# Matmul kernel: residual ring and x slots merged into one SBUF tensor, last residual group moved into a freed x slot, half-group load semaphores, loads and stores reordered, start-up casts redistributed

A Trainium2 kernel in Tile, reviewed for correctness before it was run.

## The reference

~~~python
import numpy as np
def setup_inputs():
    batch, m, k, n = 16, 512, 1024, 768
    return {
        "x": np.random.randn(batch, m, k).astype(np.float32),
        "weight": np.random.randn(k, n).astype(np.float32),
        "bias": np.random.randn(n).astype(np.float32),
        "residual": np.random.randn(batch, m, n).astype(np.float32),
    }
def reference(x: np.ndarray, weight: np.ndarray, bias: np.ndarray,
              residual: np.ndarray) -> np.ndarray:
    return (np.matmul(x, weight) + bias + residual).astype(np.float32)
import numpy as _np_drawn
_drawn = setup_inputs
def setup_inputs():
    _np_drawn.random.seed(127224572)
    return _drawn()
~~~

## The kernel before

This version passed the check below.

~~~python
from contextlib import ExitStack
import concourse.bass as bass
import concourse.tile as tile
from concourse import mybir
from concourse._compat import with_exitstack
FP32 = mybir.dt.float32
BF16 = mybir.dt.bfloat16
U32 = mybir.dt.uint32
P = 128
Q = 32
G = 8
B = 4
ORDER = ("x0a w0 w1 bias x0b r0a x1a r0b x1b r1 x2 r2 x3 r3 x4 st0 st1 r4 x5 r5 x6 st2 x7 "
         "r6 st3 st4 r7 st5 st6 st7a st7b st7c").split()
PARTS = {"": (0, 8), "a": (0, 4), "b": (4, 8)}
LAST_PARTS = {"a": (0, 4), "b": (4, 6), "c": (6, 8)}
@with_exitstack
def kernel_body(
    ctx: ExitStack,
    tc: tile.TileContext,
    x: bass.AP,
    weight: bass.AP,
    bias: bass.AP,
    residual: bass.AP,
    out: bass.AP,
):
    nc = tc.nc
    with tc.tile_critical(name="all", no_gpsimd_drain=True), ExitStack() as es:
        emit(nc, es, x, weight, bias, residual, out)
def emit(nc, es, x, weight, bias, residual, out):
    x2d = x.flatten_outer_dims()
    res2d = residual.flatten_outer_dims()
    out2d = out.flatten_outer_dims()
    M, K = x2d.shape
    N = weight.shape[1]
    R = K // P
    KQ = K // 4
    n_sub = M // P
    n_grp = n_sub // G
    n_bat = n_sub // B
    chunks = [(0, 512), (512, N - 512)]
    sp, act, dve, pool, pe = nc.sync, nc.scalar, nc.vector, nc.gpsimd, nc.tensor
    def sbuf(name, shape, dtype):
        return es.enter_context(nc.sbuf_tensor(name, shape, dtype))
    x_sb = sbuf("x_sb", [P, 2, G * K], FP32)
    ring = sbuf("ring", [P, 4, G, N], FP32)
    w_sb = sbuf("w_sb", [P, R, N], BF16)
    bias_rows = sbuf("bias_rows", [P, N], FP32)
    bias_bc = sbuf("bias_bc", [P, N], FP32)
    xb = sbuf("xb", [P, 4, B, R // 2, Q, 2], BF16)
    tq = sbuf("tq", [P, 2, B, R // 2, Q], U32)
    xt = sbuf("xt", [P, 2, B, R // 2, P], U32)
    po = es.enter_context(nc.psum_tensor("po", [P, 4, 1024], FP32))
    sems = {}
    def sem(name):
        if name not in sems:
            sems[name] = es.enter_context(nc.semaphore(name))
        return sems[name]
    def wait(eng, name, value):
        eng.wait_ge(sem(name), value)
    class Rising:
        def __init__(self, eng, name, first, step):
            self.eng, self.name, self.step = eng, name, step
            self.reg = eng.alloc_register(f"r_{name}")
            eng.reg_mov(self.reg, first)
        def wait(self):
            self.eng.wait_ge(sem(self.name), self.reg)
            self.eng.reg_add(self.reg, self.reg, self.step)
    class Fixed:
        def __init__(self, eng, name, first, step):
            self.eng, self.name, self.next, self.step = eng, name, first, step
        def wait(self):
            if self.next > 0:
                self.eng.wait_ge(sem(self.name), self.next)
            self.next += self.step
    EV0 = 2
    def group(ap, g):
        return ap[g * G * P:(g + 1) * G * P, :].rearrange("(p j) k -> p j k", p=P)
    def x_tile(s):
        sl = x_sb[:, s] if isinstance(s, int) else x_sb[:, bass.ds(s, 1)].rearrange("p o k -> p (o k)")
        return sl.rearrange("p (j k) -> p j k", k=K)
    def r_tile(s):
        return ring[:, s] if isinstance(s, int) else ring[:, bass.ds(s, 1)].rearrange(
            "p o j n -> p (o j) n")
    w_stage = ring[:, 3].rearrange("p j n -> p (j n)").rearrange("p (r n) -> p r n", n=N)
    w_rows = weight.rearrange("(p r) n -> p r n", p=P)
    def x_quarter(s, half, q):
        return x_tile(s)[:, half * B:(half + 1) * B, q * KQ:(q + 1) * KQ].rearrange(
            "p t (a j r) -> p t j a r", j=R // 2, r=2)
    def xb_words(q):
        return xb[:, q].rearrange("p t j a r -> p (t j a r)").bitcast(U32).rearrange(
            "p (t j a) -> p t j a", t=B, j=R // 2)
    def cast_w(eng, k):
        copy = eng.copy if eng is act else eng.tensor_copy
        copy(out=w_sb[:, k, :], in_=w_stage[:, k, :]).then_inc(sem("wc"), 1)
    def cast_x(s, half, q):
        act.copy(out=xb[:, q], in_=x_quarter(s, half, q)).then_inc(sem("cast"), 1)
    def move_blocks(half, q):
        for m in range(P // Q):
            act.copy(out=xt[q * Q:(q + 1) * Q, half, :, :, m * Q:(m + 1) * Q],
                     in_=tq[m * Q:(m + 1) * Q, q]).then_inc(sem("mv"), 1)
    def act_batch(s, half, tm, tqs, pt):
        for q in range(4):
            if q >= 2:
                tm.wait()
            cast_x(s, half, q)
        for q in (0, 1):
            if q == 0:
                pt.wait()
            tqs.wait()
            move_blocks(half, q)
    act.addr_align(128, max_nops=0)
    wait(act, "x0a", 16)
    for q in (0, 2, 3):
        cast_x(0, 0, q)
    tm, tqs, pt = Fixed(act, "tm", 1, 1), Fixed(act, "tq", 1, 1), Fixed(act, "pt", -B, B)
    for q in (0, 1):
        tqs.wait()
        move_blocks(0, q)
    pt.wait()
    wait(act, "w0", 16)
    cast_w(act, 3)
    wait(act, "w1", 16)
    cast_w(act, 7)
    for b, name in ((1, "x0b"), (2, "x1a"), (3, "x1b")):
        wait(act, name, 16)
        act_batch(b // 2 % 2, b % 2, tm, tqs, pt)
    xs = Rising(act, "x", 16, 16)
    tm, tqs, pt = Rising(act, "tm", 7, 1), Rising(act, "tq", 9, 1), Rising(act, "pt", 3 * B, B)
    with act.Fori(2, n_grp) as g:
        xs.wait()
        for half in (0, 1):
            act_batch(g % 2, half, tm, tqs, pt)
    def transpose_blocks(q):
        dve.transpose(out=tq[:, q], in_=xb_words(q)).then_inc(sem("tq"), 1)
    def transpose_and_move(half, q):
        words = xb_words(q)
        for m in range(P // Q):
            ins = dve.transpose(out=xt[q * Q:(q + 1) * Q, half, :, :, m * Q:(m + 1) * Q],
                                in_=words[m * Q:(m + 1) * Q])
        ins.then_inc(sem("tm"), 1)
    def evacuate(s, j, n, pt):
        pt.wait()
        rt = r_tile(s)[:, j:j + n, :]
        dve.tensor_add(out=rt, in0=po[:, j % 4:j % 4 + n, :N], in1=rt).then_inc(sem("ev"), 1)
    dve.addr_align(128, max_nops=0)
    dve.memset(bias_rows[:], 0.0).then_inc(sem("ev"), EV0)
    wait(dve, "x0a", 16)
    dve.tensor_copy(out=xb[:, 1], in_=x_quarter(0, 0, 1)).then_inc(sem("vcast"), 1)
    cast, pt = Fixed(dve, "cast", 1, 1), Fixed(dve, "pt", 2, 2)
    cast.wait()
    transpose_blocks(0)
    wait(dve, "vcast", 1)
    transpose_blocks(1)
    for q in (2, 3):
        cast.wait()
        transpose_and_move(0, q)
    wait(dve, "w1", 16)
    for k in (4, 5, 6):
        cast_w(dve, k)
    wait(dve, "bias", 16)
    dve.stream_shuffle(out=bias_bc[:], in_=bias_rows[:], mask=[0] * 32).then_inc(sem("bb"), 1)
    for q in (0, 1):
        cast.wait()
        transpose_blocks(q)
    cast.wait()
    transpose_and_move(1, 2)
    wait(dve, "r0a", 16)
    evacuate(0, 0, 2, pt)
    cast.wait()
    transpose_and_move(1, 3)
    cast, pt, rs = Rising(dve, "cast", 8, 1), Rising(dve, "pt", 4, 2), Rising(dve, "r", 16, 16)
    with dve.Fori(1, n_grp) as g:
        for half in (0, 1):
            for q in (0, 1):
                cast.wait()
                transpose_blocks(q)
            evacuate((g + 3) % 4, 2 + 4 * half, 2, pt)
            cast.wait()
            transpose_and_move(half, 2)
            if half:
                dve.wait_ge(sem("r"), rs.reg)
            else:
                rs.wait()
            evacuate(g % 4 if half else (g + 3) % 4, 0 if half else 4, 2, pt)
            cast.wait()
            transpose_and_move(half, 3)
    pt = Fixed(dve, "pt", n_sub - 4, 2)
    last = (n_grp - 1) % 4
    evacuate(last, 2, 2, pt)
    evacuate(last, 4, 2, pt)
    wait(dve, "add", 29)
    pt = Fixed(dve, "pt", n_sub - 1, 1)
    evacuate(last, 6, 1, pt)
    evacuate(last, 7, 1, pt)
    ev_end = EV0 + n_sub // 2 + 1
    wait(pool, "w0", 16)
    for k in (0, 1, 2):
        cast_w(pool, k)
    wait(pool, "bb", 1)
    def add_bias(t):
        g, j = divmod(t, G)
        rt = r_tile(g % 4)[:, j:j + 2, :]
        pool.tensor_add(out=rt, in0=rt,
                        in1=bias_bc[:, None, :].to_broadcast((P, 2, N))).then_inc(sem("add"), 1)
    adds = 0
    added = {}
    for t in range(0, n_sub - 2, 2):
        wait(pool, "ev", EV0 + t // 2 + 1)
        add_bias(t)
        adds += 1
        added[t + 1] = adds
        if t == n_sub - G - 2:
            wait(pool, "r", 16 * n_grp)
            add_bias(n_sub - 2)
            adds += 1
            assert adds == 29
    stores = []
    r_loads = 0
    for name in ORDER:
        into = name
        if name == "bias":
            wait(sp, "ev", EV0)
            src, dst = bias[None, :].to_broadcast((P // Q, N)), bias_rows[0:P:Q, :]
        elif name[0] == "w":
            k0 = int(name[1]) * (R // 2)
            src, dst = w_rows[:, k0:k0 + R // 2, :], w_stage[:, k0:k0 + R // 2, :]
        elif name[0] == "x":
            g, (j0, j1) = int(name[1]), PARTS[name[2:]]
            if g > 1:
                into = "x"
                wait(sp, "cast", 8 * (g - 1) - 1)
            if g > 2:
                wait(sp, "x", 16 * (g - 2))
            src, dst = group(x2d, g)[:, j0:j1, :], x_tile(g % 2)[:, j0:j1, :]
        elif name[0] == "r":
            g, (j0, j1) = int(name[1]), PARTS[name[2:]]
            if name != "r0a":
                into = "r"
                if r_loads:
                    wait(sp, "r", 16 * r_loads)
                r_loads += 1
            if g == 3:
                wait(sp, "wc", R)
            elif g > 3:
                wait(sp, f"st{g - 4}", 16)
            src, dst = group(res2d, g)[:, j0:j1, :], r_tile(g % 4)[:, j0:j1, :]
        else:
            g = int(name[2])
            j0, j1 = (LAST_PARTS if g == n_grp - 1 else PARTS)[name[3:]]
            end = g * G + j1
            if end == n_sub:
                wait(sp, "ev", ev_end)
            else:
                wait(sp, "add", added[end - 1])
            src, dst = r_tile(g % 4)[:, j0:j1, :], group(out2d, g)[:, j0:j1, :]
            stores.append(name)
        sp.dma_start(out=dst, in_=src).then_inc(sem(into), 16)
    for name in stores:
        wait(sp, name, 16)
    wait(pe, "wc", R)
    mv, tm, ev = Rising(pe, "mv", 8, 8), Rising(pe, "tm", 2, 2), Rising(pe, "ev", 1, 1)
    with pe.Fori(0, n_bat) as b:
        mv.wait()
        tm.wait()
        for i in range(B):
            if i % 2 == 0:
                ev.wait()
            words = xt[:, bass.ds(b % 2, 1), i].rearrange("p o j m -> p (o j) m").bitcast(
                BF16).rearrange("p j (m r) -> p j r m", r=2)
            for k in range(R):
                lhsT = words[:, k // 2, k % 2, :]
                for c, (n0, nl) in enumerate(chunks):
                    dst, rhs = po[:, i, n0:n0 + nl], w_sb[:, k, n0:n0 + nl]
                    if c == 0:
                        ins = pe.matmul(dst, lhsT=lhsT, rhs=rhs, start=(k == 0), stop=(k == R - 1))
                    else:
                        ins = pe.add_instruction(mybir.InstMatmult(
                            name=nc.get_next_instruction_name(),
                            ins=[pe.lower_ap(rhs), pe.lower_ap(lhsT, for_matmul_weights=True)],
                            outs=[pe.lower_ap(dst)],
                            start_tensor_calc=(k == 0),
                            stop_tensor_calc=(k == R - 1),
                            tile_size=(P, P), tile_position=(0, 0), ldweights=False))
            ins.then_inc(sem("pt"), 1)
_INS = ['x', 'weight', 'bias', 'residual']
_OUTS = [((16, 512, 768), 'float32')]
def kernel(**inputs):
    import numpy as _np
    import concourse.bacc as _bacc
    import concourse.tile as _tile
    from concourse import mybir as _mybir
    from concourse.bass_utils import run_bass_kernel_spmd as _run
    nc = _bacc.Bacc("TRN2", target_bir_lowering=False, num_devices=1)
    arrays, args = {}, []
    for name in _INS:
        a = _np.ascontiguousarray(inputs[name])
        if a.dtype.kind in "iu":
            a = a.astype(_np.int64)
        arrays[f"in_{name}_dram"] = a
        args.append(nc.dram_tensor(f"in_{name}_dram", a.shape, _mybir.dt.from_np(a.dtype), kind="ExternalInput").ap())
    for i, (shape, dtype) in enumerate(_OUTS):
        dt = _mybir.dt.from_np(_np.dtype(dtype))
        args.append(nc.dram_tensor(f"out_{i}_dram", shape, dt, kind="ExternalOutput").ap())
    with _tile.TileContext(nc) as tc:
        kernel_body(tc, *args)
    r = _run(nc, [arrays], core_ids=[0])
    got = tuple(r.results[0][f"out_{i}_dram"] for i in range(len(_OUTS)))
    return got[0]
~~~

## The change

The change lets the last residual group load without waiting for a ring slot to be stored, by placing the ring and both x slots in one tensor and giving group 7 the x slot that x6 has left. Early x and residual groups arrive in halves on separate semaphores (`xa`/`xb`, `ra`/`rb`), so the ScalarE loop can start at group 1. Whole-group loads signal the first-half semaphore by DMA, and the Sync engine advances the second-half count itself. The first x and weight casts are also spread over ScalarE, VectorE and GpSimd to shorten the start.

~~~diff
--- before.py
+++ after.py
@@ -9,10 +9,10 @@
 P = 128
 Q = 32
 G = 8
 B = 4
-ORDER = ("x0a w0 w1 bias x0b r0a x1a r0b x1b r1 x2 r2 x3 r3 x4 st0 st1 r4 x5 r5 x6 st2 x7 "
-         "r6 st3 st4 r7 st5 st6 st7a st7b st7c").split()
+ORDER = ("x0a w0 w1 bias x0b r0a x1a r0b x1b r1a x2a r1b x2b r2 x3 r3 st0 x4 r4 x5 st1 x6 r5 "
+         "st2 x7 r6 st3 r7 st4 st5 st6 st7a st7b st7c").split()
 PARTS = {"": (0, 8), "a": (0, 4), "b": (4, 8)}
 LAST_PARTS = {"a": (0, 4), "b": (4, 6), "c": (6, 8)}
 @with_exitstack
 def kernel_body(
@@ -41,10 +41,11 @@
     chunks = [(0, 512), (512, N - 512)]
     sp, act, dve, pool, pe = nc.sync, nc.scalar, nc.vector, nc.gpsimd, nc.tensor
     def sbuf(name, shape, dtype):
         return es.enter_context(nc.sbuf_tensor(name, shape, dtype))
-    x_sb = sbuf("x_sb", [P, 2, G * K], FP32)
-    ring = sbuf("ring", [P, 4, G, N], FP32)
+    R_SLOT, X_SLOT = G * N, G * K
+    X1, X0 = 4 * R_SLOT, 4 * R_SLOT + X_SLOT
+    data = sbuf("data", [P, X0 + X_SLOT], FP32)
     w_sb = sbuf("w_sb", [P, R, N], BF16)
     bias_rows = sbuf("bias_rows", [P, N], FP32)
     bias_bc = sbuf("bias_bc", [P, N], FP32)
     xb = sbuf("xb", [P, 4, B, R // 2, Q, 2], BF16)
@@ -75,18 +76,20 @@
             self.next += self.step
     EV0 = 2
     def group(ap, g):
         return ap[g * G * P:(g + 1) * G * P, :].rearrange("(p j) k -> p j k", p=P)
-    def x_tile(s):
-        sl = x_sb[:, s] if isinstance(s, int) else x_sb[:, bass.ds(s, 1)].rearrange("p o k -> p (o k)")
-        return sl.rearrange("p (j k) -> p j k", k=K)
-    def r_tile(s):
-        return ring[:, s] if isinstance(s, int) else ring[:, bass.ds(s, 1)].rearrange(
-            "p o j n -> p (o j) n")
-    w_stage = ring[:, 3].rearrange("p j n -> p (j n)").rearrange("p (r n) -> p r n", n=N)
+    def span(start, size):
+        return data[:, start:start + size] if isinstance(start, int) else data[:, bass.ds(start, size)]
+    def x_rows(s, j, n):
+        return span(X0 + s * (X1 - X0) + j * K, n * K).rearrange("p (j k) -> p j k", k=K)
+    def r_home(g):
+        return (g % 4) * R_SLOT + ((g + 1) // n_grp) * (X0 - 3 * R_SLOT)
+    def r_rows(home, j, n):
+        return span(home + j * N, n * N).rearrange("p (j n) -> p j n", n=N)
+    w_stage = span(3 * R_SLOT, R * N).rearrange("p (r n) -> p r n", n=N)
     w_rows = weight.rearrange("(p r) n -> p r n", p=P)
     def x_quarter(s, half, q):
-        return x_tile(s)[:, half * B:(half + 1) * B, q * KQ:(q + 1) * KQ].rearrange(
+        return x_rows(s, half * B, B)[:, :, q * KQ:(q + 1) * KQ].rearrange(
             "p t (a j r) -> p t j a r", j=R // 2, r=2)
     def xb_words(q):
         return xb[:, q].rearrange("p t j a r -> p (t j a r)").bitcast(U32).rearrange(
             "p (t j a) -> p t j a", t=B, j=R // 2)
@@ -110,27 +113,24 @@
             tqs.wait()
             move_blocks(half, q)
     act.addr_align(128, max_nops=0)
     wait(act, "x0a", 16)
-    for q in (0, 2, 3):
+    for q in (1, 2):
         cast_x(0, 0, q)
     tm, tqs, pt = Fixed(act, "tm", 1, 1), Fixed(act, "tq", 1, 1), Fixed(act, "pt", -B, B)
+    pt.wait()
     for q in (0, 1):
         tqs.wait()
         move_blocks(0, q)
-    pt.wait()
-    wait(act, "w0", 16)
-    cast_w(act, 3)
     wait(act, "w1", 16)
     cast_w(act, 7)
-    for b, name in ((1, "x0b"), (2, "x1a"), (3, "x1b")):
-        wait(act, name, 16)
-        act_batch(b // 2 % 2, b % 2, tm, tqs, pt)
-    xs = Rising(act, "x", 16, 16)
-    tm, tqs, pt = Rising(act, "tm", 7, 1), Rising(act, "tq", 9, 1), Rising(act, "pt", 3 * B, B)
-    with act.Fori(2, n_grp) as g:
-        xs.wait()
-        for half in (0, 1):
+    wait(act, "x0b", 16)
+    act_batch(0, 1, tm, tqs, pt)
+    xa, xo = Rising(act, "xa", 16, 16), Rising(act, "xb", 16, 16)
+    tm, tqs, pt = Rising(act, "tm", 3, 1), Rising(act, "tq", 5, 1), Rising(act, "pt", B, B)
+    with act.Fori(1, n_grp) as g:
+        for half, loaded in ((0, xa), (1, xo)):
+            loaded.wait()
             act_batch(g % 2, half, tm, tqs, pt)
     def transpose_blocks(q):
         dve.transpose(out=tq[:, q], in_=xb_words(q)).then_inc(sem("tq"), 1)
     def transpose_and_move(half, q):
@@ -138,70 +138,74 @@
         for m in range(P // Q):
             ins = dve.transpose(out=xt[q * Q:(q + 1) * Q, half, :, :, m * Q:(m + 1) * Q],
                                 in_=words[m * Q:(m + 1) * Q])
         ins.then_inc(sem("tm"), 1)
-    def evacuate(s, j, n, pt):
+    def evacuate(home, j, n, pt):
         pt.wait()
-        rt = r_tile(s)[:, j:j + n, :]
+        rt = r_rows(home, j, n)
         dve.tensor_add(out=rt, in0=po[:, j % 4:j % 4 + n, :N], in1=rt).then_inc(sem("ev"), 1)
     dve.addr_align(128, max_nops=0)
     dve.memset(bias_rows[:], 0.0).then_inc(sem("ev"), EV0)
     wait(dve, "x0a", 16)
-    dve.tensor_copy(out=xb[:, 1], in_=x_quarter(0, 0, 1)).then_inc(sem("vcast"), 1)
+    dve.tensor_copy(out=xb[:, 0], in_=x_quarter(0, 0, 0)).then_inc(sem("vcast"), 1)
     cast, pt = Fixed(dve, "cast", 1, 1), Fixed(dve, "pt", 2, 2)
+    wait(dve, "vcast", 1)
+    transpose_blocks(0)
     cast.wait()
-    transpose_blocks(0)
-    wait(dve, "vcast", 1)
     transpose_blocks(1)
-    for q in (2, 3):
-        cast.wait()
-        transpose_and_move(0, q)
+    cast.wait()
+    transpose_and_move(0, 2)
+    wait(dve, "pcast", 1)
+    transpose_and_move(0, 3)
     wait(dve, "w1", 16)
-    for k in (4, 5, 6):
-        cast_w(dve, k)
+    cast_w(dve, 6)
     wait(dve, "bias", 16)
     dve.stream_shuffle(out=bias_bc[:], in_=bias_rows[:], mask=[0] * 32).then_inc(sem("bb"), 1)
     for q in (0, 1):
         cast.wait()
         transpose_blocks(q)
-    cast.wait()
-    transpose_and_move(1, 2)
+    for q in (2, 3):
+        cast.wait()
+        transpose_and_move(1, q)
     wait(dve, "r0a", 16)
-    evacuate(0, 0, 2, pt)
-    cast.wait()
-    transpose_and_move(1, 3)
-    cast, pt, rs = Rising(dve, "cast", 8, 1), Rising(dve, "pt", 4, 2), Rising(dve, "r", 16, 16)
+    evacuate(r_home(0), 0, 2, pt)
+    cast, pt = Rising(dve, "cast", 7, 1), Rising(dve, "pt", 4, 2)
+    ra, ro = Rising(dve, "ra", 16, 16), Rising(dve, "rb", 16, 16)
     with dve.Fori(1, n_grp) as g:
+        before = ((g + 3) % 4) * R_SLOT
         for half in (0, 1):
             for q in (0, 1):
                 cast.wait()
                 transpose_blocks(q)
-            evacuate((g + 3) % 4, 2 + 4 * half, 2, pt)
-            cast.wait()
-            transpose_and_move(half, 2)
+            evacuate(before, 2 + 4 * half, 2, pt)
+            for q in (2, 3):
+                cast.wait()
+                transpose_and_move(half, q)
             if half:
-                dve.wait_ge(sem("r"), rs.reg)
+                ra.wait()
+                evacuate(r_home(g), 0, 2, pt)
             else:
-                rs.wait()
-            evacuate(g % 4 if half else (g + 3) % 4, 0 if half else 4, 2, pt)
-            cast.wait()
-            transpose_and_move(half, 3)
+                ro.wait()
+                evacuate(before, 4, 2, pt)
     pt = Fixed(dve, "pt", n_sub - 4, 2)
-    last = (n_grp - 1) % 4
+    last = r_home(n_grp - 1)
     evacuate(last, 2, 2, pt)
     evacuate(last, 4, 2, pt)
     wait(dve, "add", 29)
     pt = Fixed(dve, "pt", n_sub - 1, 1)
     evacuate(last, 6, 1, pt)
     evacuate(last, 7, 1, pt)
     ev_end = EV0 + n_sub // 2 + 1
-    wait(pool, "w0", 16)
-    for k in (0, 1, 2):
+    wait(pool, "x0a", 16)
+    pool.tensor_copy(out=xb[:, 3], in_=x_quarter(0, 0, 3)).then_inc(sem("pcast"), 1)
+    for k in range(6):
+        if k % 4 == 0:
+            wait(pool, f"w{k // 4}", 16)
         cast_w(pool, k)
     wait(pool, "bb", 1)
     def add_bias(t):
         g, j = divmod(t, G)
-        rt = r_tile(g % 4)[:, j:j + 2, :]
+        rt = r_rows(r_home(g), j, 2)
         pool.tensor_add(out=rt, in0=rt,
                         in1=bias_bc[:, None, :].to_broadcast((P, 2, N))).then_inc(sem("add"), 1)
     adds = 0
     added = {}
@@ -210,14 +214,21 @@
         add_bias(t)
         adds += 1
         added[t + 1] = adds
         if t == n_sub - G - 2:
-            wait(pool, "r", 16 * n_grp)
+            wait(pool, "ra", 16 * (n_grp - 1))
             add_bias(n_sub - 2)
             adds += 1
             assert adds == 29
-    stores = []
-    r_loads = 0
+    stores, whole = [], []
+    landed = {}
+    def load_into(kind, g, part):
+        name = kind + (part or "a")
+        landed[name] = landed.get(name, 0) + 16
+        assert landed[name] == 16 * (g if (kind, part) != ("r", "b") else g + 1)
+        if landed[name] > 16:
+            wait(sp, name, landed[name] - 16)
+        return name
     for name in ORDER:
         into = name
         if name == "bias":
             wait(sp, "ev", EV0)
@@ -225,38 +236,51 @@
         elif name[0] == "w":
             k0 = int(name[1]) * (R // 2)
             src, dst = w_rows[:, k0:k0 + R // 2, :], w_stage[:, k0:k0 + R // 2, :]
         elif name[0] == "x":
-            g, (j0, j1) = int(name[1]), PARTS[name[2:]]
+            g, part = int(name[1]), name[2:]
+            j0, j1 = PARTS[part]
+            if g > 0:
+                into = load_into("x", g, part)
             if g > 1:
-                into = "x"
-                wait(sp, "cast", 8 * (g - 1) - 1)
-            if g > 2:
-                wait(sp, "x", 16 * (g - 2))
-            src, dst = group(x2d, g)[:, j0:j1, :], x_tile(g % 2)[:, j0:j1, :]
+                wait(sp, "cast", 4 * (2 * g - 3 - (part == "a")) + 2)
+            if name == "x2a":
+                wait(sp, "vcast", 1)
+                wait(sp, "pcast", 1)
+            src, dst = group(x2d, g)[:, j0:j1, :], x_rows(g % 2, j0, j1 - j0)
         elif name[0] == "r":
-            g, (j0, j1) = int(name[1]), PARTS[name[2:]]
+            g, part = int(name[1]), name[2:]
+            j0, j1 = PARTS[part]
             if name != "r0a":
-                into = "r"
-                if r_loads:
-                    wait(sp, "r", 16 * r_loads)
-                r_loads += 1
+                into = load_into("r", g, part)
             if g == 3:
                 wait(sp, "wc", R)
+            elif g == n_grp - 1:
+                wait(sp, "cast", 4 * (2 * g - 1) + 2)
             elif g > 3:
                 wait(sp, f"st{g - 4}", 16)
-            src, dst = group(res2d, g)[:, j0:j1, :], r_tile(g % 4)[:, j0:j1, :]
+            src, dst = group(res2d, g)[:, j0:j1, :], r_rows(r_home(g), j0, j1 - j0)
         else:
             g = int(name[2])
             j0, j1 = (LAST_PARTS if g == n_grp - 1 else PARTS)[name[3:]]
             end = g * G + j1
             if end == n_sub:
                 wait(sp, "ev", ev_end)
             else:
                 wait(sp, "add", added[end - 1])
-            src, dst = r_tile(g % 4)[:, j0:j1, :], group(out2d, g)[:, j0:j1, :]
+            src, dst = r_rows(r_home(g), j0, j1 - j0), group(out2d, g)[:, j0:j1, :]
             stores.append(name)
         sp.dma_start(out=dst, in_=src).then_inc(sem(into), 16)
+        if name[0] in "xr" and len(name) == 2:
+            whole.append(name[0] + "b")
+        if name == "r3":
+            wait(sp, "rb", landed["rb"])
+            wait(sp, "xb", landed["xb"])
+        if name[0] in "xr" and int(name[1]) >= 3 and name != "x3":
+            for other in whole:
+                landed[other] += 16
+                sp.sem_inc(sem(other), 16)
+            whole.clear()
     for name in stores:
         wait(sp, name, 16)
     wait(pe, "wc", R)
     mv, tm, ev = Rising(pe, "mv", 8, 8), Rising(pe, "tm", 2, 2), Rising(pe, "ev", 1, 1)
~~~

## The check

The check is the build for the chip, then a run in the instruction-level simulator with its race detector on. The run must end, and the outputs must be finite and agree with the reference within bounds. The ways it can end:

A. it passes
B. a data race: two accesses to the same memory (SBUF, PSUM or DRAM) that nothing orders, a PSUM bank conflict among them
C. a semaphore race: a wait that different increments can meet, or an increment or clear that is not ordered with a wait and can change what the wait sees
D. deadlock or hang: instructions wait on each other for ever, whether the build finds the cycle, the simulator stops, or the run times out
E. NaN or inf turns up in an output or on the way
F. wrong values: finite, but they differ from the reference by more than the check allows
G. a read of memory that was never written or still holds another tile's data, or an access out of bounds
H. the build refuses the kernel: no space, an operand or instruction that the hardware rules do not allow, or a check of the builder such as low-precision accumulation
I. the chip stops the program with an error

## The review, before the run

Sizes: `n_sub`=64, `n_grp`=8, 16 batches, `R_SLOT`=6144, `X_SLOT`=8192, `X1`=24576, `X0`=32768. `data` is 160 KiB per partition, the sum of the old `x_sb` and `ring`. The total stays near 206 KiB, as before.

**Residual 7 in `X0`.** `r_home(7)` = 18432 + 14336 = 32768 = `X0`. It overwrites x6, which only ScalarE reads. ScalarE casts two quarters in batch 0 and four in every later batch, so after batch b `cast` is 4b+2. x6 ends with batch 13, at 54, and the load waits for 4·13+2 = 54. x7 sits in `X1`. The dynamic `before` never exceeds group 6, so plain `((g + 3) % 4) * R_SLOT` is right.

**x slot reuse.** Loading x_g needs batch 2g−3, or 2g−4 for part a, and the formula gives exactly that. x2a waits for `cast` 2 plus `vcast` and `pcast`, which cover the quarters VectorE and GpSimd read.

**Ring reuse.** r4, r5 and r6 wait for st0, st1 and st2. r3 overwrites `w_stage` and waits for `wc` 8: six from GpSimd, one from VectorE, one from ScalarE. No load follows in slot 3.

**Split semaphores.** `xa` rises by 16 for x1a, x2a, x3..x7, to 112. `ra` does so for r1a, r2..r7, to 112. Each load first waits for the previous total. All `load_into` assertions hold.

**Dummy increments.** `sp.sem_inc` fires after issue, not after landing. It stands only for the second half of a whole load. For r_g with g≥2, VectorE passes `ra` ≥ 16g before it reaches `rb` ≥ 16(g+1). For x_g with g≥3, ScalarE passes `xa` ≥ 16g before `xb` ≥ 16g. The data is therefore ordered by the DMA's own semaphore. Before the first dummy, Sync waits for `rb` and `xb` at 32, so no DMA increment is in flight beside it. `xb` ends at 112 and `rb` at 128, which cover all waits.

**`xb`, `tq`, `xt`.** Batch 0: VectorE waits `vcast` for q0, `cast` 1 and 2 for q1 and q2, `pcast` for q3. Batch 1 starts at `cast` 3, the loop at 7. ScalarE's loop starts at `tm` 3, `tq` 5, `pt` 4, which fit one prologue batch after batch 0. VectorE rewrites `tq` only after a cast that follows ScalarE's moves. Its `xt` writes for batch b follow an evacuation with `pt` ≥ 4(b−1).

**PSUM.** Evacuation order is unchanged. Pair p on TensorE needs `ev` ≥ p+1, meaning pair p−2 is out. The count ends at 2+31+2 = 35 = `ev_end`. The loop leaves `pt` at 60, where the tail begins.

**Deadlock.** Following Sync in order: x3 needs `cast` 14, reachable with x1, r0 and PE batch 0. x4 needs 22 with x2 and r1. x5 needs 30 after the `xb` increment at r3. x6 needs 38 with r3, and x7 needs 46 with r4. r7 needs 54 with r5 and x6. st4 and later come after r7. GpSimd's `ra` ≥ 112 at t=54 needs only r7. No cycle appears.

**Bias and stores.** Tile 62 gets its bias as add 29, before VectorE's `wait(dve, "add", 29)`. st7a waits for 31, st7b for 32, st7c for `ev_end`. Arithmetic and dtypes are unchanged.

**Least trust.** The new symbolic addresses, `((g + 1) // n_grp)` and the negative factor in `s * (X1 - X0)`, depend on expression lowering. By value they stay within 24576..40960. Next comes mixing DMA and Sync increments on `rb` and `xb`; the waits at r3 order them. The GpSimd strided cast uses the pattern VectorE's copy already used.

Chances: A 85%, B 3%, C 4%, D 2%, E 0.5%, F 1%, G 1%, H 3%, I 0.5%.

Forecast: A

## The result

The version passed the check. It also gave the right result on a Trainium2 chip.

## An earlier try

An earlier version of this change failed with a semaphore race:

~~~text
SemaphoreRace: Activation (I-870) waits for semaphore $110 xb >= 32, which can be met by SP (I-356) (incremented it to 32) and also by SP (I-363) (incremented it to 48): on hardware the wait may pass after either.
~~~

From that version to this one:

~~~diff
--- before.py
+++ after.py
@@ -219,7 +219,7 @@
             add_bias(n_sub - 2)
             adds += 1
             assert adds == 29
-    stores = []
+    stores, whole = [], []
     landed = {}
     def load_into(kind, g, part):
         name = kind + (part or "a")
@@ -271,9 +271,15 @@
             stores.append(name)
         sp.dma_start(out=dst, in_=src).then_inc(sem(into), 16)
         if name[0] in "xr" and len(name) == 2:
-            other = name[0] + "b"
-            landed[other] = landed.get(other, 0) + 16
-            sp.sem_inc(sem(other), 16)
+            whole.append(name[0] + "b")
+        if name == "r3":
+            wait(sp, "rb", landed["rb"])
+            wait(sp, "xb", landed["xb"])
+        if name[0] in "xr" and int(name[1]) >= 3 and name != "x3":
+            for other in whole:
+                landed[other] += 16
+                sp.sem_inc(sem(other), 16)
+            whole.clear()
     for name in stores:
         wait(sp, name, 16)
     wait(pe, "wc", R)
~~~

## Which parts matter

Each of these was run through the same check:

- the change without its part at lines 166 to 198 (from `cast.wait()`) of the kernel before: deadlocked ("DeadlockException: Deadlock detected! / simulate(): machine quiescent with 26 timeline(s) still parked — deadlock: /   core 0 I-164: parked on SemWait { wait: SyncWait { sync_type: semaphore, id: 113, ant_name: Some("pcast"), wait_mode: sem_ge_imm, wait_value: Some(1), wait_reg: None }, receive_overhead_ns: 7 }")

## Why

**The mixed semaphores `xb` and `rb`.** This place decided the outcome, because the earlier try failed here. In that try Sync ran `sp.sem_inc(sem(other), 16)` directly after it issued each whole load. By the values in the message, the increment to 32 is x2b's DMA and the increment to 48 is Sync's own, made for x3.

Between issuing x2b and x3, Sync waits for `ra` ≥ 16, `xa` ≥ 32 and `cast` ≥ 14. None of these says that x2b has landed, since 14 casts end with x1's second half. With x1b landed (16) and x2b still in flight, Sync's 16 could bring `xb` to 32. ScalarE would then pass its wait and could cast x2's second half before it arrived. `rb` had the same exposure between r1b and r2; the message names only `xb`.

The final version collects the names in `whole`. At r3 it runs `wait(sp, "rb", landed["rb"])` and `wait(sp, "xb", landed["xb"])`, both 32, and only then adds 16 to `rb` for r2, to `xb` for x3 and to `rb` for r3. From there only Sync raises these two semaphores, in program order. The pause cannot hang: 32 comes from loads already issued, and ScalarE and VectorE first need 48 in trip g=3.

**What such an increment proves.** It does not say that a load landed. The data is ordered by the DMA's own semaphore. ScalarE's `((0, xa), (1, xo))` waits `xa` ≥ 16g first. VectorE passes `ra` ≥ 16g in the second half of trip g, before it needs `rb` ≥ 16(g+1) in the next trip. Reversing either order would let a second half be read early (not run).

**Residual 7 over x6.** `r_home(7)` is 32768, which is `X0`. ScalarE makes two casts in batch 0 and four in each later batch, so x6 is finished at 4·13+2 = 54. That is the value of `4 * (2 * g - 1) + 2`. One less would leave x6's last cast, a quarter of its second half, unprotected (not run).

**The redistributed casts.** VectorE reads quarter 0 of x0a and GpSimd quarter 3, so `cast` alone does not cover x2a. The lines `wait(sp, "vcast", 1)` and `wait(sp, "pcast", 1)` close that. ScalarE rewrites `xb[:, 3]` only after `tm` reaches 2, which follows VectorE's transpose of GpSimd's quarter.

The run without lines 166 to 198 shows that these parts belong together. That range ends at the head of GpSimd's start-up loop, so GpSimd's `pcast` increment is missing. VectorE's `wait(dve, "pcast", 1)`, after `transpose_and_move(0, 2)`, and Sync's wait before x2a stayed. No other instruction raises `pcast`, and the message shows a wait parked on it. It does not name the engine. The same range also holds GpSimd's weight casts 3 to 5 and VectorE's new loop, so without it `wc` could reach at most 5 of 8 and VectorE's loop would wait on `r`, which nothing raises.

**`xt` and PSUM.** In the loop the evacuation still precedes the moves. Batch 2 follows `pt` ≥ 4 and batch 3 follows `pt` ≥ 8, so TensorE has finished with the half being overwritten. `ev` ends at 35, as `ev_end` expects.

**Not settled.** Neither wait at r3 was removed alone, and no speed is shown.

## On a chip

The result states that this version gave the right output on a Trainium2 chip, so what stays open is whether every timing does; how many runs were made is not shown. The order itself rests on the code's waits and on the simulator's race detector.

## The review in hindsight

The forecast was right. The deciding step was "Before the first dummy, Sync waits for `rb` and `xb` at 32, so no DMA increment is in flight beside it", together with the remark that the increment fires after issue and the data is ordered by `xa` and `ra`. The earlier try lacked those two waits, raised the semaphores right after each whole load, and failed as a semaphore race.

The weak point is the ranking. The review gave least trust to the symbolic addresses and put the mixed increments second. The range it gave for those addresses, 24576..40960, fits the x slots but not `r_home`, which starts at 0. It also did not show the exposure of raising `xb` right after x3: x1b's 16 plus Sync's 16 reaching 32 without x2b. This is the one place that the earlier try shows to have failed.

## What to carry to other kernels

When an engine raises by itself a semaphore that DMAs also raise, check that every earlier DMA increment has landed first; otherwise the sum can satisfy a wait meant for a load still in flight. The Trainium skill's page on DMA bandwidth and descriptors describes the same effect for two DMAs sharing a semaphore. Check separately which wait orders the data, since an increment made after issue, with no wait for the load in between, proves nothing about landing. When work moves to another engine, move its increment and all waits on it together: the run with one part left out hung on `pcast`.
